# A change to a kernel

A Trainium2 kernel in raw Bass. Each change is traced through the code before it is run; then its result is given, and at the end why.

## The inputs

From the reference program:

~~~python
D_MODEL = 1024
BATCH = 1
SEQ = 512
DEPTH = 2
A_HEADS = 4
A_DK = 128
A_DV = 128
A_KD = A_HEADS * A_DK
A_WIDTH = A_HEADS * A_DV
A_CHUNK = 64
B_Q_HEADS = 8
B_KV_HEADS = 2
B_HEAD_DIM = 64
B_WIDTH = B_Q_HEADS * B_HEAD_DIM
B_KV_WIDTH = B_KV_HEADS * B_HEAD_DIM
WINDOW = 128
ROPE_DIM = B_HEAD_DIM // 4
ROPE_THETA = 500000.0
AB_IN_WIDTH = 2 * A_KD + 2 * A_WIDTH + B_WIDTH + 2 * B_KV_WIDTH
AB_OUT_WIDTH = A_WIDTH + B_WIDTH
POOL_WINDOWS = (2, 4, 8, 16)
POOL_GROUPS = 4
POOL_GROUP = D_MODEL // POOL_GROUPS
D_FF = 2816
CONV_WIDTH = 3
N_EVEN = (DEPTH + 1) // 2
N_ODD = DEPTH // 2
ALPHA = (2.0 * DEPTH) ** 0.25
BETA = (8.0 * DEPTH) ** -0.25
LN_EPS = 1e-5
RMS_EPS = 1e-6
F32 = jnp.float32
CTX_LEN = 256
GRID_W = 64
N_EVEN_2 = (DEPTH + 1) // 2
N_ODD_2 = DEPTH // 2
N_MOD = 6
EPS = 1e-6
MIX_WIDTH = D_MODEL
FOURIER_WIDTH = MIX_WIDTH // 2
FOURIER_GROUPS = 4
FOURIER_GROUP_DIM = FOURIER_WIDTH // FOURIER_GROUPS
GLA_HEADS = 4
GLA_DV = GLA_VAL_WIDTH // GLA_HEADS
def setup_inputs(seed=0):
    out = dict(first_inputs(seed))
    for name, value in second_inputs(seed + 1).items():
        if name != "x":
            out[name + "_2"] = value
    return out
def setup_inputs(seed=0):
    import zlib
    import numpy as np
    out = dict(_drawn_inputs(seed))
    spreads = {}
    factors = {'hgrn_norm_g': 8.0,
     'attn_sinks': 8.0,
     'pool_scale': 8.0,
     'ffn_conv_b': 8.0,
     'g_norm_mix_2': 3.739,
     'g_norm_ffn_2': 3.175,
     'g_norm_final_2': 2.723,
     'g_gla_out_2': 7.183,
     'g_q_2': 8.0,
     'g_k_2': 8.0,
     'b_ffn_conv_2': 3.739}
    for name, (base, spread) in spreads.items():
        noise = np.random.default_rng([zlib.crc32(name.encode()), seed]).standard_normal(out[name].shape)
        drawn = base * np.exp(spread * noise) if base else spread * noise
        out[name] = __import__('jax').numpy.asarray(drawn.astype(out[name].dtype))
    for name, factor in factors.items():
        out[name] = (out[name] * factor).astype(out[name].dtype)
    return out
~~~

## The kernel

This version passes the check below. Parts that the changes do not touch are left out, as marked.

~~~python
from contextlib import ExitStack, contextmanager
import numpy as np
import concourse.bass as bass
from concourse import mybir
F32 = mybir.dt.float32
F32R = mybir.dt.float32r
I32 = mybir.dt.int32
U8 = mybir.dt.uint8
ALU = mybir.AluOpType
ACT = mybir.ActivationFunctionType
AX = mybir.AxisListType
P = 128
D = 1024
KD = D // P
CTX, LAT = 256, 512
TALL = CTX + LAT
CHUNK = 128
LEVELS = 7
F_FF = 2816
# ... lines 20 to 25 stand in the diff
NEG = -1.0e30
TWO_PI = 2.0 * np.pi
LATS = slice(CTX, TALL)
HEAD_ORDER = [0, 2, 4, 6, 1, 3, 5, 7]
class Ticket:
    def __init__(self, counter, value, loop):
        self.counter, self.value, self.loop = counter, value, loop
class Counter:
    def __init__(self, name, sem):
        self.name, self.sem, self.value = name, sem, 0
class Loop:
    def __init__(self, index, count, strides):
        self.index, self.count, self.strides, self.closed = index, count, strides, False
class Program:
    def __init__(self, nc, ctx):
# ... lines 41 to 47 stand in the diff
        for t in tickets:
            if t is None:
                continue
            value = t.value
            if t.loop is not None and t.loop.closed:
                value += (t.loop.count - 1) * t.loop.strides.get(t.counter.name, 0)
            inside = t.loop is not None and not t.loop.closed
            key = (engine, t.counter.name, inside)
            if self.waited.get(key, -1) >= value:
                continue
            self.waited[key] = value
            if inside:
                value = self.engines[engine].snap(value + t.loop.index * t.loop.strides.get(t.counter.name, 0))
            due.append((t.counter.sem, value))
        for sem, value in due:
            self.engines[engine].wait_ge(sem, value)
    def previous(self, t):
        return Ticket(t.counter, t.value - t.loop.strides[t.counter.name], t.loop)
    def done(self, name, instruction, step=1):
        c = self.counters[name]
        instruction.then_inc(c.sem, step)
        c.value += step
        return Ticket(c, c.value, self.loop)
    def at(self, name):
        return Ticket(self.counters[name], self.counters[name].value, self.loop)
    def pe(self, instruction):
        return self.done("pe", instruction)
    def act(self, instruction):
        return self.done("act", instruction)
    def dve(self, instruction):
        return self.done("dve", instruction)
# ... lines 79 to 81 left out
    def repeat(self, count, **strides):
        start = {k: c.value for k, c in self.counters.items()}
        self.waited = {}
        with self.nc.Fori(0, count) as i:
            loop = self.loop = Loop(i, count, strides)
            yield i
        made = {k: c.value - start[k] for k, c in self.counters.items() if c.value != start[k]}
        assert made == strides, f"a pass of this loop adds {made}"
        loop.closed, self.loop, self.waited = True, None, {}
        for k, n in strides.items():
            self.counters[k].value += (count - 1) * n
class Kernel:
    def __init__(self, nc, ctx, ins, out):
        self.nc, self.ins, self.out = nc, ins, out
        self.p = Program(nc, ctx)
        self.slot = 0
# ... lines 98 to 100 left out
        sb = lambda name, shape, dt=F32: ctx.enter_context(nc.sbuf_tensor(name, shape, dt))
        self.x = sb("x", [P, KD, TALL])
        self.h_hi = sb("h_hi", [P, KD, TALL], F32R)
        self.h_lo = sb("h_lo", [P, KD, TALL], F32R)
# ... lines 105 to 107 left out
        self.ones = sb("ones", [P, P])
        self.ident = sb("ident", [P, P])
        self.mods1 = sb("mods1", [P, 2, NMOD])
        self.mods2 = sb("mods2", [P, 2, NMOD, 2])
        self.small = sb("small", [P, SMALL_COLS])
# ... lines 113 to 118 stand in the diff
        self.x_tile, self.sq_free, self.tmp_free = [None] * KD, [None, None], [None, None]
    def col(self, name, i=0, n=1):
        at = SMALL[name][0] + i
        return self.small[:, at:at + n]
    def load(self, dst, src, *after):
        p = self.p
        p.wait("sp", *after)
        return p.done("load", self.nc.sync.dma_start(dst, src), 16)
# ... lines 127 to 131 left out
    table, at = {}, 0
# ... lines 133 to 136 left out
SMALL, SMALL_COLS = _small_table()
# ... lines 138 to 140 left out
class Stream:
    def __init__(self, k, name, first, count, kt, hi, lo, tokens, token_major=False):
# ... lines 143 to 152 stand in the diff
        tile = n if isinstance(n, int) else k.nc.sync.snap(n + self.first)
        p.wait("sp", k.free_w[s])
        cols = self.kt * P
        return p.done(f"w{s}", k.nc.sync.dma_start(k.w_raw[s][:, 0:cols], self.dram(tile)), 16)
    def split(self, s, loaded):
        k, p = self.k, self.k.p
        cols = self.kt * P
        raw, hi, lo = (t[s][:, 0:cols] for t in (k.w_raw, k.w_hi, k.w_lo))
        p.wait("act", loaded, k.free_hl[s])
        high = p.act(k.nc.scalar.activation(hi, raw, ACT.Copy))
        p.wait("dve", high)
        low = p.dve(k.nc.vector.tensor_tensor(lo, raw, hi.bitcast(F32), ALU.subtract))
        k.free_w[s] = low
        return low
    def product(self, s, low, ps):
# ... lines 168 to 171 left out
        if self.token_major:
            first = 0 if self.tokens == TALL else CTX
# ... lines 174 to 179 left out
                                                stop=c == self.kt - 1 and n == 2)
        else:
# ... lines 182 to 187 stand in the diff
        k.free_hl[s] = product
        return product
    def step(self, n, s, consume, has_next, has_fetch):
        k, p = self.k, self.k.p
        ps = k.ps[:, 2 * s:2 * s + 2, :]
        product = self.product(s, self.low[s], ps)
        if has_next:
            self.low[1 - s] = self.split(1 - s, self.loaded[1 - s])
        if has_fetch:
# ... lines 197 to 202 stand in the diff
        self.loaded, self.low = [None, None], [None, None]
        s = self.s0 = k.slot
        self.loaded[s] = self.fetch(0, s)
        self.loaded[1 - s] = self.fetch(1, 1 - s) if self.count > 1 else None
        self.low[s] = self.split(s, self.loaded[s])
        self.loaded[s] = self.fetch(2, s) if self.count > 2 else None
    def run(self, consume, **strides):
# ... lines 210 to 215 stand in the diff
            for n in ns:
                self.step(n, s0 if n % 2 == 0 else 1 - s0, consume, n + 1 < count, n + 3 < count)
        passes = (count - 2 - 3) // 2
        if passes < 2:
            tiles(range(count))
# ... lines 221 to 237 stand in the diff
        self.load(self.small[:, :], ins["small"])
        self.load(self.ident[:, :], ins["ident"])
# ... lines 240 to 293 stand in the diff
        if block == 0:
            return self.mods1[:, layer, at]
        return self.mods2[:, layer, at, seg]
    def split(self, f, t0, tn, value, made):
        p, nc = self.p, self.nc
        hi, lo = self.h_hi[:, f, t0:t0 + tn], self.h_lo[:, f, t0:t0 + tn]
        p.wait("act", made)
        high = p.act(nc.scalar.activation(hi, value, ACT.Copy))
        p.wait("dve", high)
        return p.dve(nc.vector.tensor_tensor(lo, value, hi.bitcast(F32), ALU.subtract))
    def residual(self, block, layer, m, tokens, gate=None):
        x_ready = self.x_done
        def consume(n, s, ps, product):
            p, nc = self.p, self.nc
            p.wait("dve", product, x_ready if isinstance(n, int) else None)
# ... lines 309 to 317 left out
    def column_sum(self, src, t0, tn, bank, square):
        p, nc = self.p, self.nc
        p.wait("pe", self.ones_set, self.bank_free)
# ... lines 321 to 346 left out
        t0, tn = CTX, LAT
        mean = self.mean[:, 0:tn]
        summed = self.column_sum(self.x, t0, tn, 6, False)
        p.wait("dve", summed)
        p.wait("act", summed)
        made = self.bank_free = p.dve(nc.vector.tensor_scalar(mean, self.ps[:, 6, 0:tn], 1.0 / D, None, ALU.mult))
# ... lines 353 to 356 left out
        summed = self.column_sum(self.x, t0, tn, 7, True)
# ... lines 358 to 366 left out
    def modulate1(self, layer, m, plain=None):
        p, nc = self.p, self.nc
        for f in range(KD):
            x = self.x[:, f, LATS]
            h = self.tmp[f % 2][:, 0:LAT] if plain is None else plain[:, f, :]
            p.wait("act", self.x_tile[f], self.mods_made, self.tmp_free[f % 2], self.sq_free[f % 2])
# ... lines 373 to 381 left out
    def rms_modulate(self, layer, m, gain, tokens):
        p, nc = self.p, self.nc
        for t0, tn, bank in segments(tokens):
            gains = self.gain[:, bank, :]
            p.wait("dve", self.mods_made, self.gain_read)
            gained = p.dve(nc.vector.tensor_tensor(gains, self.mods2[:, layer, (m + 1) * KD:(m + 2) * KD, bank],
                                                   self.col(gain, layer * KD, KD), ALU.mult))
            summed = self.column_sum(self.x, t0, tn, 6 + bank, True)
            rstd = self.reciprocal_root(t0, tn, 6 + bank, summed, D, EPS)
            for f in range(KD):
# ... lines 392 to 394 left out
                p.wait("act", gained, scaled)
                made = p.act(nc.scalar.activation(h, h, ACT.Identity, scale=self.gain[:, bank, f:f + 1],
# ... lines 397 to 417 stand in the diff
                    return self.small[:, at + j:at + j + 1] if isinstance(j, int) else self.small[:, bass.ds(j + at, 1)]
                def bias(j, part):
                    at = base_b + layer * parts * FT + part * FT + half * FG
                    return self.small[:, at + j:at + j + 1] if isinstance(j, int) else self.small[:, bass.ds(j + at, 1)]
                def convolve(j, part, ps, product, kept):
                    out = conv[part]
                    shifts = ((2, 0), (1, 1), (0, 2)) if block == 0 else ((1, 0), (0, 1), (-1, 2))
                    p.wait("act", product, kept)
                    for t0, tn, bank in segments(tokens):
                        centre = next(tap for d, tap in shifts if d == 0)
                        first = p.act(nc.scalar.activation(out[:, t0:t0 + tn], ps[:, bank, 0:tn], ACT.Identity,
# ... lines 429 to 440 left out
                tall = slice(t_first, TALL)
                def consume(n, s, ps, product):
# ... lines 443 to 446 left out
                    if is_u:
                        made = convolve(j, 0, ps, product, up.kept.get("silu"))
                        p.wait("act", made, up.kept.get("gated"))
# ... lines 450 to 456 stand in the diff
                        made = convolve(j, 1, ps, product, up.kept.get("gated"))
                        p.wait("dve", made, up.kept["silu"], up.kept.get("low"))
                        gated = p.dve(nc.vector.tensor_tensor(g[:, tall], act[:, tall], conv[1][:, tall], ALU.mult))
                        read = made
                    else:
                        p.wait("dve", product, up.kept["silu"], up.kept.get("low"))
                        read = gated = p.dve(nc.vector.tensor_tensor(g[:, tall], act[:, tall], ps[:, 1, 0:LAT], ALU.mult))
# ... lines 464 to 467 left out
                    low = up.kept["low"] = p.dve(nc.vector.tensor_tensor(lo, g[:, tall], hi.bitcast(F32), ALU.subtract))
                    self.g_done = low
                    return (read,)
# ... lines 471 to 478 stand in the diff
        orig = up.step
        def step(n, s, c, has_next, has_fetch):
# ... lines 481 to 483 left out
        up.step = step
        up.run(consume, act=conv + 2, dve=2 * conv + 2)
    def keep(self, dst, tokens, scale=1.0, func=ACT.Copy):
        t_first = TALL - tokens
        def consume(n, s, ps, product):
            p, nc = self.p, self.nc
            p.wait("act", product, self.z_free if isinstance(n, int) else None)
            for t0, tn, bank in segments(tokens):
                at = dst[:, n if isinstance(n, int) else bass.ds(n, 1), t0 - t_first:t0 - t_first + tn]
                if not isinstance(n, int):
                    at = at.rearrange("p o t -> p (o t)")
                self.z_done = p.act(nc.scalar.activation(at, ps[:, bank, 0:tn], func, scale=scale))
            return (self.z_done,)
        return consume
    def keep_token_major(self, dst, tokens, n0=0):
        tiles = tokens // P
        def consume(n, s, ps, product):
            p, nc = self.p, self.nc
            p.wait("act", product, self.z_free)
            for b in range((tiles + 3) // 4):
                m = min(4, tiles - 4 * b)
                self.z_done = p.act(nc.scalar.activation(
                    dst[:, 4 * b:4 * b + m, (n0 + n) * P:(n0 + n + 1) * P],
                    ps[:, b, 0:m * P].rearrange("p (t f) -> p t f", f=P), ACT.Copy))
            return (self.z_done,)
        return consume
    def straight(self, name, first, count, kt, hi, lo, tokens, consume, token_major=False, **strides):
        st = Stream(self, name, first, count, kt, hi, lo, tokens, token_major)
        st.start(self.h_done)
        st.run(consume, **strides)
# ... lines 514 to 516 left out
        read = ready
# ... lines 518 to 541 left out
    def load_masks(self, masks, name, att, after):
# ... lines 543 to 545 left out
        loaded = self.load(wide, self.ins[name], after)
        p.wait("pool", loaded)
# ... lines 548 to 553 left out
        last = None
# ... lines 555 to 568 left out
    def even_mixer1(self):
        p, nc, ins = self.p, self.nc, self.ins
        self.z_free = None
# ... lines 572 to 583 stand in the diff
            self.straight("out1", 0, KD, KD, self.h_hi, self.h_lo, LAT, self.residual(0, 0, 2, LAT), dve=2)
    def hgrn(self, ins, z, v, z_done):
        p, nc = self.p, self.nc
        H, NC = 4, LAT // CHUNK
        W = H * LAT
        with ExitStack() as ctx:
            sb = lambda name, shape, dt=F32: ctx.enter_context(nc.sbuf_tensor(name, shape, dt))
            flat = lambda a, i: a[:, i:i + H, :].rearrange("p h t -> p (h t)")
            q, f, gate = flat(z, 0), flat(z, 4), flat(z, 8)
            k = sb("hk", [P, W])
# ... lines 594 to 602 stand in the diff
            loaded, zeroed = self.load_masks(masks, "masks1", att, None)
            raw, e, prob, one_less = (lb[:, i * H:(i + 1) * H] for i in range(4))
            p.wait("dve", self.consts)
            made = p.dve(nc.vector.tensor_tensor(e, self.col("lb_raw", 0, H), self.col("lb_raw", 0, H), ALU.subtract))
            p.wait("act", made, z_done)
# ... lines 608 to 616 left out
            p.wait("dve", z_done)
# ... lines 618 to 704 left out
        summed = self.sq_free[n % 2] = p.pe(nc.tensor.matmul(self.ps[:, bank, 0:tn], self.ones[:, :], t, start=True, stop=True))
# ... lines 706 to 713 left out
    def transposes(self, dst, src, units, made):
        p, nc = self.p, self.nc
        for b0 in range(0, len(units), 8):
            pair = (b0 // 8) % 2
            group = units[b0:b0 + 8]
            p.wait("pe", made, self.att_free[pair])
            rows_n = group[0][0].stop - group[0][0].start
            for i, (rows, cols) in enumerate(group):
                last = nc.tensor.matmul(self.ps[:, 4 + 2 * pair + i // 4, (i % 4) * P:(i % 4) * P + rows_n], src[rows, cols],
                                        self.ident[rows, rows], is_transpose=True, start=True, stop=True)
            last = p.pe(last)
            p.wait("act", last)
            n = len(group)
            got = self.ps[:, 4 + 2 * pair:6 + 2 * pair, :].rearrange("p b (i t) -> p (b i) t", t=P)[:, 0:n, 0:rows_n]
            self.att_free[pair] = self.evicted = p.act(nc.scalar.activation(dst[:, b0:b0 + n, 0:rows_n], got, ACT.Copy))
        return last
    def window_attention(self, ins, z, zk, v, z_done):
        p, nc = self.p, self.nc
        NB, QT, NQ = LAT // P, 4, 8
        with ExitStack() as ctx:
# ... lines 734 to 738 left out
            kk = sb("kk1", [P, 2, LAT])
            mask = sb("wmask", [P, 2 * P])
# ... lines 741 to 747 stand in the diff
            p.wait("dve", loaded, self.h_done)
            made = p.dve(nc.vector.tensor_copy(ang[:, :], pos_i[:, :]))
# ... lines 750 to 769 left out
            for j in range(QT + 1):
                x = z[:, 12 + j, :] if j < QT else zk[:, 0, :]
                bank = 4 + j % 2
                p.wait("pe", loaded, z_done, rotated[j - 2] if j > 1 else self.h_done)
# ... lines 774 to 847 left out
    def pool_mixer(self, layer):
        p, nc, ins = self.p, self.nc, self.ins
        with ExitStack() as ctx:
# ... lines 851 to 856 left out
            gated = p.dve(nc.vector.tensor_tensor(gate[:, :], self.mods1[:, layer, 2 * KD:3 * KD], self.col("pool_scale", 0, KD), ALU.mult))
            p.wait("dve", self.h_done, loaded)
# ... lines 859 to 880 left out
    def even_mixer2(self):
        p, nc, ins = self.p, self.nc, self.ins
# ... lines 883 to 906 stand in the diff
        done = None
        for g in range(4):
            p.wait("pe", loaded, z_done, done, self.att_free[0], self.att_free[1])
            for t in range(TALL // P):
                last = nc.tensor.matmul(self.ps[:, 4 + t // 2, (t % 2) * 256:(t % 2) * 256 + 256],
# ... lines 912 to 918 stand in the diff
                nt = tn // P
                for part in range(2):
# ... lines 921 to 923 left out
                                                stop=part == 1 and t == nt - 1)
            got = p.pe(last)
# ... lines 926 to 932 stand in the diff
        p, nc, ins = self.p, self.nc, self.ins
        T, H, NC = TALL, 4, TALL // CHUNK
        W = 2 * T
        with ExitStack() as ctx:
            sb = lambda name, shape, dt=F32: ctx.enter_context(nc.sbuf_tensor(name, shape, dt))
            flat = lambda i, n: z[:, i:i + n, :].rearrange("p h t -> p (h t)")
# ... lines 939 to 941 left out
            att = sb("gatt", [P, H * NC, P])
# ... lines 943 to 953 stand in the diff
            made = p.dve(nc.vector.tensor_scalar(q, q, 0.125, None, ALU.mult))
            free = made
            sums = []
            for d in range(2):
                p.wait("pe", loaded, free, self.h_done)
# ... lines 959 to 1055 left out
            for h in range(H):
# ... lines 1057 to 1067 left out
                for t0, tn, bank in segments(T):
# ... lines 1069 to 1078 left out
                    p.wait("dve", silu)
# ... lines 1080 to 1083 left out
    def attention(self):
        p, nc, ins = self.p, self.nc, self.ins
        T, NH, NKV, NT = TALL, 8, 2, LAT // P
        NS = T // P
        with ExitStack() as ctx:
# ... lines 1089 to 1097 left out
            self.load(cos[:, :], ins["cos2"], self.h_done)
            self.load(sin[:, :], ins["sin2"])
# ... lines 1100 to 1107 stand in the diff
                x, gain = (k[:, j, :], self.col("gk")) if j < NKV else (q[:, j - NKV, :], self.col("gq"))
                parts = [(t0, tn) for t0, tn, _ in segments(T)] if j < NKV else [(0, LAT)]
                for t0, tn in parts:
# ... lines 1111 to 1116 left out
                    if tn == LAT:
                        p.wait("pe", normed, loaded, rs_free if j else None)
                        got = p.pe(nc.tensor.matmul(self.ps[:, 6, :], rot[:, :], xs, start=True, stop=True))
                        p.wait("dve", got, loaded, roped)
# ... lines 1121 to 1123 left out
                        ready = roped = p.dve(nc.vector.tensor_tensor(xs, xs, turned[:, :], ALU.add))
# ... lines 1125 to 1176 left out
    def final_norm(self):
        p, nc = self.p, self.nc
        summed = self.column_sum(self.x, CTX, LAT, 6, True)
        rstd = self.reciprocal_root(CTX, LAT, 6, summed, D, EPS)
        p.wait("dve", rstd)
        for f in range(KD):
            x = self.x[:, f, LATS]
            made = p.dve(nc.vector.scalar_tensor_tensor(x, x, self.col("gfin", f), self.rstd[:, LATS], ALU.mult, ALU.mult))
            p.wait("sp", made)
            stored = p.done("store", nc.sync.dma_start(self.out[:, f, :], x), 16)
        p.wait("sp", stored)
def build(nc, ins, out):
    with ExitStack() as ctx:
# ... lines 1190 to 1209 stand in the diff
        k.rms_modulate(0, 3, "gffn", TALL)
        k.ffn(1, 0, TALL)
# ... lines 1212 to 1253 left out
    r, col = np.meshgrid(np.arange(LAT // 64), np.arange(64), indexing="ij")
# ... lines 1255 to 1258 left out
    per = np.zeros(64, np.float32)
# ... lines 1260 to 1262 left out
def tiles(w, pad=None):
    rows, cols = w.shape
    return w.reshape(rows // P, P, cols // P, P).transpose(2, 1, 0, 3).reshape(cols // P, P, (rows // P) * P)
def columns(a):
    return np.moveaxis(a.reshape(*a.shape[:-1], a.shape[-1] // P, P), -1, 0).reshape(P, -1)
def layout(inputs):
# ... lines 1269 to 1274 left out
    parts = {
# ... lines 1276 to 1282 left out
        "cb2": columns(g["b_ffn_conv_2"]), "inv_freq": c["inv_freq"],
        "sinks": np.broadcast_to(g["attn_sinks"][:, HEAD_ORDER], (P, 8)),
# ... lines 1285 to 1292 stand in the diff
    a["pool"] = np.concatenate([tiles(g["pool_w"][0, i]) for i in range(4)])
    for name, up, down in (("0", g["ffn_w_up"], g["ffn_w_down"]), ("1", g["w_ffn_up_2"], g["w_ffn_down_2"])):
        for layer in range(2):
# ... lines 1296 to 1303 left out
    a["qkv"] = tiles(g["w_qkv_2"][0])
# ... lines 1305 to 1311 left out
    ins = {n: nc.dram_tensor(f"in_{n}", v.shape, mybir.dt.from_np(v.dtype), kind="ExternalInput").ap()
           for n, v in arrays.items()}
# ... lines 1314 to 1317 left out
~~~

## The check

Each version is built for the chip and then run in the instruction-level simulator with its race detector on. The run must end, and the outputs must be finite and agree with the reference within bounds. A version can fail by a data race, a semaphore race, a deadlock, NaN or inf, wrong values, a read of memory that it has not written, or a refusal by the build. The simulator fills memory that was never written with NaN and refuses most reads of bytes that still belong to an earlier tile.

## Change 1, to the kernel above

~~~diff
--- before.py
+++ after.py
@@ -20,6 +20,9 @@
 FT = F_FF // P
 FG = FT // 2
 NMOD = 6 * KD
+JW = 192
+JOBS = 6 * D // JW
+SEG_OF = {1: 0, 2: 1}
 BANK = 512
 ALPHA = 4.0 ** 0.25
 LN_EPS, RMS_EPS, EPS = 1e-5, 1e-6, 1e-6
@@ -41,7 +44,7 @@
         self.nc, self.loop, self.waited = nc, None, {}
         self.engines = {"pe": nc.tensor, "act": nc.scalar, "dve": nc.vector, "pool": nc.gpsimd, "sp": nc.sync}
         self.counters = {}
-        for name in ("pe", "act", "dve", "pool", "w0", "w1", "m0", "m1", "load", "store", "early"):
+        for name in ("pe", "act", "dve", "pool", "w0", "w1", "m0", "m1", "load", "store", "r0", "r1", "turn"):
             self.counters[name] = Counter(name, ctx.enter_context(nc.semaphore(f"done_{name}")))
     def wait(self, engine, *tickets):
         due = []
@@ -113,6 +116,11 @@
         self.mean = sb("mean", [P, LAT])
         self.rstd = sb("rstd", [P, TALL])
         self.gain = sb("gain", [P, 2, KD])
+        self.c_act = sb("c_act", [P, 3 * KD])
+        self.turn = sb("turn", [NMOD, 2, P])
+        self.rows = nc.dram_tensor("mod_rows", (4, 2, 6 * D), F32, kind="Internal").ap()
+        self.modulations_done = []
+        self.turn_read = self.columns_read = None
         self.tmp = [sb(f"tmp{i}", [P, LAT]) for i in range(2)]
         self.ps = ctx.enter_context(nc.psum_tensor("ps", [P, 8, BANK], F32))
         self.x_done = self.h_done = self.gain_read = self.bank_free = self.mods_made = None
@@ -143,10 +151,17 @@
         self.k, self.source, self.first, self.count, self.kt = k, k.ins[name], first, count, kt
         self.hi, self.lo, self.tokens, self.token_major = hi, lo, tokens, token_major
         self.kept = {}
+        self.jobs = None
     def dram(self, n):
         if isinstance(n, int):
             return self.source[n + self.first, :, :]
         return self.source[bass.ds(n, 1), :, :].rearrange("o p c -> (o p) c")
+    def host(self, jobs):
+        self.jobs, self.job0, self.pending = jobs, 1 if self.count > KD else 0, False
+        jobs.start(self.k.slot if self.job0 == 0 else 1 - self.k.slot)
+        return self
+    def hosted(self, n):
+        return not isinstance(n, int) or self.job0 <= n < self.job0 + self.jobs.count
     def fetch(self, n, where):
         k, p = self.k, self.k.p
         s = where
@@ -182,6 +197,7 @@
             for c in range(self.kt):
                 for n, (a, b) in enumerate(((wh, self.hi), (wh, self.lo), (wl, self.hi))):
                     for t0, tn, bank in segments(self.tokens):
+                        t0 -= TALL - b.shape[2]
                         last = nc.tensor.matmul(ps[:, bank, 0:tn], a[:, c, :], b[:, c, t0:t0 + tn],
                                                 start=c == 0 and n == 0, stop=c == self.kt - 1 and n == 2)
         product = p.pe(last)
@@ -197,6 +213,13 @@
             self.loaded[1 - s] = self.fetch(n + 3, 1 - s)
         k.free_ps[s] = list(consume(n, s, ps, product))
         self.ready = ()
+        if self.jobs is not None:
+            j = n - self.job0
+            if self.pending:
+                self.jobs.reduce(j - 1, 1 - s)
+            self.pending = self.hosted(n)
+            if self.pending:
+                self.jobs.compute(j, s)
     def start(self, *ready):
         k = self.k
         self.ready = ready
@@ -210,6 +233,10 @@
         k, p = self.k, self.k.p
         s0, count = self.s0, self.count
         total = {"pe": 2, "act": 2, "dve": 2, "w0": 16, "w1": 16}
+        if self.jobs is not None:
+            nv = len(self.jobs.vectors)
+            for name, n in (("pe", 2), ("act", 2), ("dve", 2 * nv * KD), ("m0", 16), ("m1", 16), ("r0", 16), ("r1", 16)):
+                total[name] = total.get(name, 0) + n
         for name, n in strides.items():
             total[name] = total.get(name, 0) + n
         def tiles(ns):
@@ -221,17 +248,93 @@
         else:
             tiles(range(2))
             with p.repeat(passes, **total) as i:
-                carry = lambda t: Ticket(t.counter, t.value, p.loop)
+                carry = lambda t: t and Ticket(t.counter, t.value, p.loop)
                 k.free_hl = [carry(t) for t in k.free_hl]
                 k.free_w = [carry(t) for t in k.free_w]
                 k.free_ps = [[carry(t) for t in ts] for ts in k.free_ps]
                 self.low = [carry(t) for t in self.low]
                 self.loaded = [carry(t) for t in self.loaded]
                 self.kept = {name: carry(t) for name, t in self.kept.items()}
+                if self.jobs is not None:
+                    self.jobs.kept = {name: carry(t) for name, t in self.jobs.kept.items()}
+                    self.jobs.made = carry(self.jobs.made)
                 for u in range(2):
                     self.step(i * 2 + (2 + u), s0 if u == 0 else 1 - s0, consume, True, True)
             tiles(range(2 + 2 * passes, count))
+        if self.jobs is not None:
+            if self.pending:
+                self.jobs.reduce(count - 1 - self.job0, s0 if count % 2 else 1 - s0)
+            k.modulations_done = self.jobs.read_all()
         k.slot = s0 if count % 2 == 0 else 1 - s0
+class Space:
+    def __init__(self, k, ctx, name):
+        sb = lambda n, shape: ctx.enter_context(k.nc.sbuf_tensor(f"{n}_{name}", shape, F32))
+        self.k = k
+        self.raw = [sb(f"m_raw{s}", [P, KD, JW]) for s in range(2)]
+        self.acc = [sb(f"m_acc{s}", [P, 2, JW]) for s in range(2)]
+        self.row = [sb(f"m_row{s}", [1, 2, JW]) for s in range(2)]
+class Modulations:
+    def __init__(self, space, block, layer, first, count, vectors):
+        k = space.k
+        self.k, self.block, self.layer, self.first, self.count, self.vectors = k, block, layer, first, count, vectors
+        nv = len(vectors)
+        self.raw = space.raw
+        self.acc, self.row = ([t[:, 0:nv, :] for t in ts] for ts in (space.acc, space.row))
+        self.kept = {"stored0": k.p.at("r0"), "stored1": k.p.at("r1")}
+        self.after = list(k.modulations_done)
+    def fetch(self, j, s, *after):
+        k, p = self.k, self.k.p
+        first = (self.layer * JOBS) + self.first
+        src = k.ins["ada_w" if self.block == 0 else "w_mod"]
+        if isinstance(j, int):
+            at = src[first + j, :, :]
+        else:
+            at = src[bass.ds(k.nc.sync.snap(j + first), 1), :, :].rearrange("o p c -> (o p) c")
+        p.wait("sp", *after)
+        self.kept[f"loaded{s}"] = p.done(f"m{s}", k.nc.sync.dma_start(
+            self.raw[s][:, :, :].rearrange("p k n -> p (k n)"), at), 16)
+    def start(self, s0, *after):
+        self.fetch(0, s0, *self.after, *after)
+        self.fetch(1, 1 - s0)
+    def compute(self, j, s):
+        k, p, nc = self.k, self.k.p, self.k.nc
+        static = isinstance(j, int)
+        p.wait("dve", self.kept[f"loaded{s}"], self.kept[f"stored{s}"], k.c_done if static else None)
+        made = [None] * len(self.vectors)
+        for kk in range(KD):
+            for i, v in enumerate(self.vectors):
+                c = k.c_act[:, v * KD + kk:v * KD + kk + 1]
+                w, acc = self.raw[s][:, kk, :], self.acc[s][:, i, :]
+                if kk == 0:
+                    made[i] = p.dve(nc.vector.tensor_scalar(acc, w, c, None, ALU.mult))
+                else:
+                    p.wait("dve", made[i])
+                    made[i] = p.dve(nc.vector.scalar_tensor_tensor(acc, w, c, acc, ALU.mult, ALU.add))
+        self.made = made[-1]
+        if not static or j + 2 < self.count:
+            self.fetch(j + 2, s, self.made)
+    def reduce(self, j, s):
+        k, p, nc = self.k, self.k.p, self.k.nc
+        p.wait("pe", self.made, self.kept[f"stored{s}"], k.ones_set if isinstance(j, int) else None)
+        for i in range(len(self.vectors)):
+            last = nc.tensor.matmul(k.ps[0:1, 4 + s, i * JW:(i + 1) * JW], k.ones[:, 0:1], self.acc[s][:, i, :],
+                                    start=True, stop=True)
+        summed = p.pe(last)
+        p.wait("act", summed, self.kept[f"stored{s}"])
+        n = len(self.vectors) * JW
+        row = self.row[s][:, :, :].rearrange("p v n -> p (v n)")
+        read = p.act(nc.scalar.activation(row, k.ps[0:1, 4 + s, 0:n], ACT.Copy))
+        rows = k.rows[self.block * 2 + self.layer, :, :].rearrange("v (j n) -> v j n", n=JW)[0:len(self.vectors)]
+        if isinstance(j, int):
+            out = rows[:, self.first + j, :]
+        else:
+            out = rows[:, bass.ds(nc.gpsimd.snap(j + self.first), 1), :].rearrange("v o n -> v (o n)")
+        p.wait("pool", read)
+        self.kept[f"stored{s}"] = p.done(
+            f"r{s}", nc.gpsimd.dma_start(out.unsqueeze(0), self.row[s][:, :, :]), 16)
+        self.stores = [self.kept["stored0"], self.kept["stored1"]]
+    def read_all(self):
+        return [self.made, *self.stores]
 class Stages(Kernel):
     def constants(self):
         p, nc, ins = self.p, self.nc, self.ins
@@ -240,54 +343,43 @@
         self.load(self.x[:, :, LATS], ins["x"])
         self.consts = self.load(self.x[:, :, 0:CTX], ins["ctx"])
         self.ones_set = p.pool(nc.gpsimd.memset(self.ones[:, :], 1.0))
-    def conditioning(self, ctx):
-        p, nc = self.p, self.nc
-        per = 4
-        raw = [ctx.enter_context(nc.sbuf_tensor(f"m_raw{i}", [P, per, KD, P], F32)) for i in range(2)]
-        c = ctx.enter_context(nc.sbuf_tensor("c_act", [P, 3, KD], F32))
+    def condition_start(self):
+        p, nc = self.p, self.nc
         p.wait("act", self.consts)
-        silu = p.act(nc.scalar.activation(c[:, :, :].rearrange("p a k -> p (a k)"), self.col("c1", 0, 24), ACT.Silu))
-        p.wait("pe", silu)
-        state = {"read": [None, None], "freed": [None, None]}
-        for block, (name, ncol, c0) in enumerate((("ada_w", 1, 0), ("w_mod", 2, 1))):
-            src = self.ins[name]
-            loads = 2 * NMOD // per
-            mods = (self.mods1 if block == 0 else self.mods2)
-            flat = mods[:, :, :].rearrange("p l m -> p (l m)") if block == 0 else \
-                mods[:, :, :, :].rearrange("p l m c -> p (l m) c")
-            def one(n, s):
-                if not isinstance(n, int):
-                    n = nc.sync.snap(n)
-                p.wait("sp", state["read"][s])
-                at = src[n, :, :] if isinstance(n, int) else src[bass.ds(n, 1), :, :].rearrange("o p c -> (o p) c")
-                loaded = p.done(f"m{s}", nc.sync.dma_start(raw[s][:, :, :, :].rearrange("p f k n -> p (f k n)"), at), 16)
-                p.wait("pe", loaded, state["freed"][s])
-                for f in range(per):
-                    for kk in range(KD):
-                        last = nc.tensor.matmul(self.ps[:, s, f * ncol:(f + 1) * ncol], raw[s][:, f, kk, :],
-                                                c[:, c0:c0 + ncol, kk], start=kk == 0, stop=kk == KD - 1)
-                product = state["read"][s] = p.pe(last)
-                p.wait("dve", product)
-                where = slice(n * per, (n + 1) * per) if isinstance(n, int) else bass.ds(n * per, per)
-                bias = self.small[:, SMALL["ada_b" if block == 0 else "mod_b"][0]:][:, where]
-                acc = self.ps[:, s, 0:per * ncol]
-                if block == 0:
-                    made = nc.vector.tensor_tensor(flat[:, where], acc, bias, ALU.add)
-                else:
-                    made = nc.vector.tensor_tensor(flat[:, where, :], acc.rearrange("p (f c) -> p f c", c=2),
-                                                   bias.unsqueeze(2).to_broadcast([P, per, 2]), ALU.add)
-                state["freed"][s] = p.dve(made)
-            one(0, 0)
-            one(1, 1)
-            with p.repeat(loads // 2 - 1, pe=2, dve=2, m0=16, m1=16) as i:
-                state = {key: [Ticket(t.counter, t.value, p.loop) for t in ts] for key, ts in state.items()}
-                for u in range(2):
-                    one(i * 2 + (2 + u), u)
-            self.mods_made = state["freed"][1]
-            p.wait("dve", self.mods_made)
-            for m in (KD, 4 * KD):
-                part = mods[:, :, m:m + KD] if block == 0 else mods[:, :, m:m + KD, :].rearrange("p l m c -> p l (m c)")
-                self.mods_made = p.dve(nc.vector.tensor_scalar(part, part, 1.0, None, ALU.add))
+        self.c_done = p.act(nc.scalar.activation(self.c_act[:, :], self.col("c1", 0, 3 * KD), ACT.Silu))
+        with ExitStack() as ctx:
+            jobs = Modulations(Space(self, ctx, "start"), 0, 0, 0, JOBS // 2 - 1, [0])
+            jobs.start(0)
+            for n in range(jobs.count):
+                jobs.compute(n, n % 2)
+                jobs.reduce(n, n % 2)
+            self.modulations_done = jobs.read_all()
+        self.columns_of(0, 0, [0], 0, 2 * KD)
+    def columns_of(self, block, layer, vectors, f0, f1):
+        p, nc = self.p, self.nc
+        n, nv = f1 - f0, len(vectors)
+        turn, mods = self.turn, self.mods1 if block == 0 else self.mods2
+        rows = self.rows[block * 2 + layer, :, :].rearrange("v (f c) -> v f c", c=P)
+        for v in range(nv):
+            p.wait("sp", *self.modulations_done, self.turn_read)
+            loaded = p.done("turn", nc.sync.dma_start(turn[0:n, v, :], rows[v, f0:f1, :]), 16)
+        p.wait("pe", loaded, self.columns_read)
+        for v in range(nv):
+            last = nc.tensor.matmul(self.ps[:, 7, v * n:(v + 1) * n], turn[0:n, v, :], self.ident[0:n, 0:n],
+                                    is_transpose=True, start=True, stop=True)
+        self.turn_read = p.pe(last)
+        p.wait("dve", self.turn_read, self.consts)
+        bias = self.col("ada_b" if block == 0 else "mod_b", layer * NMOD + f0, n)
+        for v in range(nv):
+            out = mods[:, layer, f0:f1] if block == 0 else mods[:, layer, f0:f1, SEG_OF[vectors[v]]]
+            made = p.dve(nc.vector.tensor_tensor(out, self.ps[:, 7, v * n:(v + 1) * n], bias, ALU.add))
+        self.columns_read = self.mods_made = made
+        p.wait("dve", made)
+        for m in (KD, 4 * KD):
+            if f0 <= m < f1:
+                for v in range(nv):
+                    out = mods[:, layer, m:m + KD] if block == 0 else mods[:, layer, m:m + KD, SEG_OF[vectors[v]]]
+                    self.mods_made = p.dve(nc.vector.tensor_scalar(out, out, 1.0, None, ALU.add))
     def mod(self, block, layer, m, f, seg=1):
         at = m * KD + f if isinstance(f, int) else f + m * KD
         at = slice(at, at + 1) if isinstance(at, int) else bass.ds(at, 1)
@@ -397,21 +489,24 @@
                                                   bias=self.mod(1, layer, m, f, seg=bank)))
                 self.h_done = self.tmp_free[f % 2] = self.split(f, t0, tn, h, made)
         self.gain_read = made
-    def ffn(self, block, layer, tokens):
+    def ffn(self, block, layer, tokens, hosting=None):
         p, nc = self.p, self.nc
         with ExitStack() as ctx:
             sb = lambda name, shape, dt=F32: ctx.enter_context(nc.sbuf_tensor(f"{name}_{block}{layer}", shape, dt))
-            t_first = 0 if tokens == TALL else CTX
-            g_hi, g_lo = sb("g_hi", [P, FG, TALL], F32R), sb("g_lo", [P, FG, TALL], F32R)
+            t_first = TALL - tokens
+            g_hi, g_lo = sb("g_hi", [P, FG, tokens], F32R), sb("g_lo", [P, FG, tokens], F32R)
             conv = [sb("conv_u", [P, TALL]), sb("conv_v", [P, TALL])]
             act = sb("silu_u", [P, TALL])
             g = sb("gated", [P, TALL])
+            self.job_space = Space(self, ctx, f"{block}{layer}") if hosting else None
             cw, cb, parts = ("fcw", "fcb", 1) if block == 0 else ("cw2", "cb2", 2)
             base_w, base_b = SMALL[cw][0], SMALL[cb][0]
             down_done = self.h_done
             for half in range(2):
                 up = Stream(self, f"up{block}{layer}", half * 2 * FG, 2 * FG, KD, self.h_hi, self.h_lo, tokens)
                 up.start(self.h_done)
+                if hosting:
+                    up.host(hosting.pop(0)(self.job_space))
                 def taps(j, part, tap):
                     width = parts * 3 * FT
                     at = base_w + layer * width + (part * 3 + tap) * FT + half * FG
@@ -450,7 +545,7 @@
                         up.kept["silu"] = p.act(nc.scalar.activation(act[:, tall], conv[0][:, tall], ACT.Silu))
                         return (made,)
                     where = j if isinstance(j, int) else bass.ds(j, 1)
-                    hi, lo = g_hi[:, where, tall], g_lo[:, where, tall]
+                    hi, lo = g_hi[:, where, :], g_lo[:, where, :]
                     if not isinstance(j, int):
                         hi, lo = hi.rearrange("p o t -> p (o t)"), lo.rearrange("p o t -> p (o t)")
                     if block == 1:
@@ -471,8 +566,12 @@
                 self.run_pairs(up, consume, block, tokens)
                 down = Stream(self, f"down{block}{layer}", half * KD, KD, FG, g_hi, g_lo, tokens)
                 down.start(self.g_done)
+                if hosting:
+                    down.host(hosting.pop(0)(self.job_space))
                 down.run(self.residual(block, layer, 5, tokens))
                 down_done = self.free_hl[1 - self.slot]
+                if half == 1 and hosting:
+                    hosting.pop(0)()
     def run_pairs(self, up, consume, block, tokens):
         n_seg = len(segments(tokens))
         conv = n_seg * (1 if block == 0 else 2)
@@ -572,12 +671,19 @@
         NC = LAT // CHUNK
         with ExitStack() as ctx:
             sb = lambda name, shape, dt=F32: ctx.enter_context(nc.sbuf_tensor(name, shape, dt))
-            z = sb("z1", [P, 16, LAT])
-            zk = sb("zk1", [P, 1, LAT])
+            z = sb("z1", [P, 22, LAT])
             v = sb("v1", [P, NC, 5 * P])
-            self.straight("in1", 0, 16, KD, self.h_hi, self.h_lo, LAT, self.keep(z, LAT), act=2)
-            self.straight("in1", 16, 1, KD, self.h_hi, self.h_lo, LAT, self.keep(zk, LAT))
-            self.straight("in1", 17, 5, KD, self.h_hi, self.h_lo, LAT, self.keep_token_major(v, LAT), token_major=True)
+            with ExitStack() as inner:
+                st = Stream(self, "in1", 0, 22, KD, self.h_hi, self.h_lo, LAT)
+                st.start(self.h_done)
+                st.host(Modulations(Space(self, inner, "in1"), 0, 0, JOBS // 2 - 1, JOBS // 2 + 1, [0]))
+                st.run(self.keep(z, LAT), act=2)
+                self.columns_of(0, 0, [0], 2 * KD, NMOD)
+            for f in range(5):
+                units = [(slice(0, P), slice(t * P, (t + 1) * P)) for t in range(NC)]
+                self.transposes(v[:, :, f * P:(f + 1) * P], z[:, 17 + f, :], units, self.z_done)
+            self.z_done = self.evicted
+            zk = z[:, 16:17, :]
             z_done = self.z_done
             self.hgrn(ins, z, v, z_done)
             self.window_attention(ins, z, zk, v, z_done)
@@ -594,9 +700,9 @@
             b = sb("hb", [P, W])
             comb = sb("hcomb", [P, W])
             att = sb("hatt", [P, H * NC, P])
-            kd_t = sb("hkdt", [P, H * NC, P])
+            kd_t = flat(z, 18).rearrange("p (n c) -> p n c", c=P)
             state = f.rearrange("p (h c v) -> p h c v", h=H, c=NC)
-            reset = sb("hreset", [P, LAT])
+            reset = self.mean
             masks = sb("hmasks", [P, LEVELS + 1, P], U8)
             lb = sb("hlb", [P, 4 * H])
             loaded = self.load(reset[:, :], ins["reset1"])
@@ -741,7 +847,7 @@
             s = sb("scores1", [P, NQ, 2 * P])
             pt = sb("probs1t", [P, 2 * NQ, P])
             m, rs, es = sb("wm", [P, NQ]), sb("wrs", [P, NQ]), sb("wes", [P, NQ])
-            o = sb("wo", [P, QT, LAT])
+            o = z[:, 8:12, :]
             self.load(rot[:, :, :], ins["rot1"], self.h_done)
             self.load(mask[:, :], ins["wmask"])
             loaded = self.load(pos_i[:, :], ins["positions"].to_broadcast([P, LAT]))
@@ -883,24 +989,28 @@
         T = TALL
         with ExitStack() as ctx:
             sb = lambda name, shape, dt=F32: ctx.enter_context(nc.sbuf_tensor(name, shape, dt))
+            v = sb("v2", [P, T // P, 4 * P])
             z = sb("z2", [P, 9, T])
-            v = sb("v2", [P, T // P, 4 * P])
-            self.z_free = self.h_done
-            self.straight("in2", 0, 9, KD, self.h_hi, self.h_lo, T, self.keep(z, T), act=4)
-            self.straight("in2", 9, 4, KD, self.h_hi, self.h_lo, T, self.keep_token_major(v, T), token_major=True)
             with ExitStack() as inner:
-                u = inner.enter_context(nc.sbuf_tensor("u2", [P, 4, T], F32))
-                self.straight("in2", 13, 4, KD, self.h_hi, self.h_lo, T, self.keep(u, T))
-                self.fourier(inner, u, self.z_done)
+                more = inner.enter_context(nc.sbuf_tensor("z2more", [P, 8, T], F32))
+                self.z_free = self.h_done
+                self.straight("in2", 0, 9, KD, self.h_hi, self.h_lo, T, self.keep(z, T), act=4)
+                self.straight("in2", 9, 8, KD, self.h_hi, self.h_lo, T, self.keep(more, T), act=4)
+                z_done = self.z_done
+                for f in range(4):
+                    units = [(slice(0, P), slice(t * P, (t + 1) * P)) for t in range(T // P)]
+                    self.transposes(v[:, :, f * P:(f + 1) * P], more[:, f, :], units, z_done)
+                self.z_free = self.evicted
+                self.fourier(inner, more, z_done)
             self.gla(z, v)
             self.straight("out2", 0, KD, KD, self.h_hi, self.h_lo, T, self.residual(1, 0, 2, T), dve=4)
-    def fourier(self, ctx, u, z_done):
+    def fourier(self, ctx, more, z_done):
         p, nc, ins = self.p, self.nc, self.ins
         sb = lambda name, shape, dt=F32: ctx.enter_context(nc.sbuf_tensor(name, shape, dt))
         feat = sb("dft_f", [P, 2 * P])
         lat, con = sb("dft_lat", [P, 2, LAT // P, LAT]), sb("dft_ctx", [P, 2, CTX // P, CTX])
-        a = sb("dft_a", [P, TALL // P, 2 * P])
-        f = sb("dft_o", [P, TALL])
+        a = more[:, 0:2, :].rearrange("p k t -> p (k t)").rearrange("p (t c) -> p t c", c=2 * P)
+        f, u = more[:, 2, :], more[:, 4:8, :]
         self.load(feat[:, :], ins["dft_f"], self.z_free)
         self.load(lat[:, :, :, :], ins["dft_lat"])
         loaded = self.load(con[:, :, :, :], ins["dft_ctx"])
@@ -912,7 +1022,7 @@
                                         u[:, g, t * P:(t + 1) * P], feat[:, :], start=True, stop=True)
             got = p.pe(last)
             p.wait("act", got, done)
-            rows = p.act(nc.scalar.activation(a[:, :, :], self.ps[:, 4:7, :].rearrange("p b (i c) -> p (b i) c", c=2 * P), ACT.Copy))
+            rows = p.act(nc.scalar.activation(a, self.ps[:, 4:7, :].rearrange("p b (i c) -> p (b i) c", c=2 * P), ACT.Copy))
             p.wait("pe", rows)
             for t0, tn, bank in segments(TALL):
                 basis = con if bank == 0 else lat
@@ -926,7 +1036,7 @@
             p.wait("act", got, done)
             p.act(nc.scalar.activation(f[:, 0:CTX], self.ps[:, 4, 0:CTX], ACT.Copy))
             made = p.act(nc.scalar.activation(f[:, CTX:TALL], self.ps[:, 5, 0:LAT], ACT.Copy))
-            done = self.split(g, 0, TALL, f[:, :], made)
+            done = self.split(g, 0, TALL, f, made)
         self.h_done = done
         self.att_free = [done, done]
     def gla(self, z, v):
@@ -943,11 +1053,11 @@
             kd_t = [sb(f"gkdt{d}", [P, 2 * NC, P]) for d in range(2)]
             masks = sb("gmasks", [P, 2 * LEVELS + 1, P], U8)
             reset = sb("greset", [P, T])
-            wg = sb("gwg", [16, 4, P])
+            wg = self.tmp[0][0:16, :].rearrange("p (f c) -> p f c", c=P)
             ends = sb("gends", [P, 2, 2 * NC])
             loga = comb
             start = self.h_done
-            self.load(wg[:, :, :], ins["w_gate"], start)
+            self.load(wg, ins["w_gate"], start)
             self.load(reset[:, :], ins["reset2"])
             loaded, zeroed = self.load_masks(masks, "masks2", att, start)
             p.wait("dve", start)
@@ -1100,8 +1210,13 @@
             loaded = self.load(rot[:, :], ins["rot2"])
             self.straight("qkv", 0, 8, KD, self.h_hi, self.h_lo, LAT, self.keep(q, LAT), act=2)
             self.straight("qkv", 8, 2, KD, self.h_hi, self.h_lo, T, self.keep(k, T), act=4)
-            self.straight("qkv", 10, 2, KD, self.h_hi, self.h_lo, T, self.keep_token_major(v, T), token_major=True)
+            vf = s[:, 0, 0:2, :]
+            self.straight("qkv", 10, 2, KD, self.h_hi, self.h_lo, T, self.keep(vf, T))
             z_done = self.z_done
+            for f in range(2):
+                units = [(slice(0, P), slice(t * P, (t + 1) * P)) for t in range(NS)]
+                self.transposes(v[:, :, f * P:(f + 1) * P], vf[:, f, :], units, z_done)
+            z_done = self.evicted
             h_read = self.free_hl[1 - self.slot]
             roped = None
             for j in range(NKV + NH):
@@ -1190,20 +1305,30 @@
         k = Stages(nc, ctx, ins, out)
         k.att_free, k.rstd_free, k.z_free = [None, None], None, None
         k.constants()
-        with ExitStack() as early:
-            k.conditioning(early)
+        k.condition_start()
         k.x_tile = [k.consts] * KD
         k.x_done = k.consts
         k.modulate1(0, 0)
         k.even_mixer1()
         k.layer_norm(0)
         k.modulate1(0, 3)
-        k.ffn(0, 0, LAT)
+        half = JOBS // 2
+        k.ffn(0, 0, LAT, [
+            lambda space: Modulations(space, 0, 1, 0, half + 1, [0]),
+            lambda space: Modulations(space, 1, 0, 0, KD, [1, 2]),
+            lambda space: Modulations(space, 0, 1, half - 1, half + 1, [0]),
+            lambda space: Modulations(space, 1, 0, KD, KD, [1, 2]),
+            lambda: k.columns_of(0, 1, [0], 0, NMOD)])
         k.layer_norm(1)
         k.pool_mixer(1)
         k.layer_norm(2)
         k.modulate1(1, 3)
-        k.ffn(0, 1, LAT)
+        k.ffn(0, 1, LAT, [
+            lambda space: Modulations(space, 1, 1, 0, half + 1, [1, 2]),
+            lambda space: Modulations(space, 1, 0, 2 * KD, KD, [1, 2]),
+            lambda space: Modulations(space, 1, 1, half - 1, half + 1, [1, 2]),
+            lambda space: Modulations(space, 1, 0, 3 * KD, KD, [1, 2]),
+            lambda: (k.columns_of(1, 0, [1, 2], 0, NMOD), k.columns_of(1, 1, [1, 2], 0, NMOD))])
         k.layer_norm(3)
         k.rms_modulate(0, 0, "gmix", TALL)
         k.even_mixer2()
@@ -1285,8 +1410,8 @@
     }
     a["small"] = np.concatenate([parts[n] for n in SMALL], 1)
     for name, w in (("ada_w", g["ada_w"]), ("w_mod", g["w_mod_2"])):
-        t = np.concatenate([tiles(w[0]), tiles(w[1])])
-        a[name] = t.reshape(-1, 4, P, D).transpose(0, 2, 1, 3).reshape(-1, P, 4 * D)
+        t = w.reshape(2, KD, P, JOBS, JW).transpose(0, 3, 2, 1, 4).reshape(2 * JOBS, P, KD * JW)
+        a[name] = np.concatenate([t, np.zeros((2, P, KD * JW), np.float32)])
     w = g["ab_w_in"][0]
     a["in1"] = tiles(np.concatenate([w[:, 0:1024], w[:, 1536:2048], w[:, 2048:2816], w[:, 1024:1536]], 1))
     a["out1"] = tiles(g["ab_w_out"][0])
~~~

### Trace

1. Hunks in order.
- Constants: JW=192, JOBS=6*1024/192=32, SEG_OF.
- Semaphores: "early" goes; "r0", "r1", "turn" come.
- Kernel: SBUF `c_act`, `turn` [48,2,128]; DRAM `mod_rows` (4,2,6144).
- Stream: `host`, `hosted`, `t0 -= TALL - b.shape[2]`, job calls in `step`, totals and carries in `run`.
- `Space` and `Modulations`: raw, acc and row pairs, PSUM bank 4+s, DMA in on sp (m0/m1), DMA out on pool (r0/r1).
- `condition_start`, `columns_of` (bank 7) replace `conditioning`.
- ffn: g_hi/g_lo sized by `tokens`; hosting.
- even_mixer1: one 22-tile stream, transposes, `zk` a view; hgrn reuses z 18..21 and `mean`; window attention puts `o` in z 8..11.
- even_mixer2, fourier, gla, attention: feature-major v with transposes, and reused buffers.
- build and layout: hosting lists, weights in jobs, two zero pads.

2. Layout of jobs. `w.reshape(2, KD, P, JOBS, JW)` takes row kk*128+p, column j*192+n, and becomes [layer, j, p, kk, n]. `fetch` reads `src[layer*32+first+j]` into raw[p, kk, n]. `c_act[:, v*KD+kk]` is silu of c at kk*128+p. The sum over partitions through `ones[:, 0:1]` finishes the product. The old code used `c[:, a, k]` with a outer, so the flat index agrees.

3. `condition_start`: count = 15, first 0, vectors [0]. Job j uses slot j%2; `fetch(j+2)` runs while j+2<15. It makes 15*192 = 2880 columns, and `columns_of(0,0,[0],0,16)` needs 2048. The in1 hosting has first = 15, count 17: 15..31. Its columns 16..48 span 2048..6143, covered by jobs 10..31. The first ten jobs of that span were stored at the start and waited on at `columns_of(0,0,[0],0,16)` by sp, which waits `modulations_done` = made and both stores. Closed.

4. Does `reduce` protect row and acc? `compute` at slot s waits `kept[stored s]`, whose DMA came after the act copy, after the matmul. So acc, PSUM bank 4+s and row are free. At first use `k.p.at("r0")` gives value 0 or the current one. The matmul into bank 4+s waits stored too. Row output: row [1,nv,192]; `out.unsqueeze(0)` is [1,nv,192]. Width nv*192 = 384 fits a bank.

5. Do stores on one semaphore overlap? r0's next store follows `stored0` through compute, so one DMA per semaphore is in flight. For m0: `fetch(j+2, s)` waits `made` at slot s, which waited `loaded s`. One in flight. "turn": with nv=2 two DMAs on "turn" are issued, and `p.wait("pe", loaded)` waits for the last value, the full total. The second issue is preceded only by waits already met. A total of both is a full count, so it is sound. The next `columns_of` waits `turn_read`, after loaded.

6. The loop totals. With 22 tiles in in1: passes = (22-2-3)//2 = 8; tiles 2..17 in the loop, 18..21 after. job0 = 1 as 22>8; jobs.count 17, hosted n = 1..17. In the loop each pass: step n=2+2i, pending True from n=1, reduces j-1 = n-2, computes n-1. At u=0: s=s0, `reduce(j-1, 1-s)`. Jobs start at `1 - k.slot`, with k.slot = s0 at that point; n=1 uses slot 1-s0, job 0. Consistent. Loop computes jobs 1..16 and always fetches j+2: up to 18, while count is 17: jobs 17 and 18. src index 0*32+15+18 = 33, inside 66. For layer 1, first 15: 32+15+18 = 65, the last of 66 rows. Inside. n=18: reduces j-1=16 at 1-s, not hosted, pending False. The count matches.
Per pass: pe 2, act 2, dve 2*nv*8, m 16 each, r 16 each. Stream itself pe 2, act 2, dve 2, plus act=2 for keep over LAT (one segment each). Matches.

7. Two overrun fetches in flight at the end: m0/m1 writing jobs 17, 18 into raw. `fetch(j+2)` of job 15 and 16 in the loop. `read_all` returns made and the stores only, not `loaded`. The `Space` is freed on leaving `inner`. Who waits for those two loads before the bytes are given to hgrn's buffers? In even_mixer1, `columns_of` runs inside `inner`, its sp waiting on `modulations_done` and `turn_read`. A wait on m0 comes later only if another Modulations starts: its compute waits its own `loaded`, a higher m0 value. hgrn then allocates buffers such as `hk` over `m_raw` and writes after `z_done`-type tickets. Are the DMAs ordered before? sp issue is not completion order, as the Trainium skill's DMA page states that DMAs through one engine are not ordered. Which later events imply it? None printed.

8. Does the overrun really occur? In `compute`: `if not static or j + 2 < self.count: self.fetch(j + 2, s, self.made)`. In the loop j is an expression, so static False. The last pass i=7: n=16, j=15, fetch 17; n=17, j=16, fetch 18. It does occur. Nothing computes them, since n=18 is not hosted. The pads in `layout` admit the overrun reads on purpose; the row count is safe, but the destination is not waited for.

9. What lands in those bytes? Each load is 128*6144 B = 786 KB, about 2 µs or more. After it is issued, the in1 stream still runs tiles 18..21, each 24 matmuls of 512 columns, then `columns_of` and 20 transposes. A race detector works by ordering, not time. hgrn allocates `hk`, `hb`, `hcomb`, `hatt` at W=2048 floats = 8 KiB; m_raw is 6 KiB a slot. Since z and v stay outside `inner`, the space of `Space` is the next allocated in hgrn, so `hk` and its neighbours overlap m_raw0 and m_raw1. The writers of `hk` and `hb` there follow z_done.

10. Could a later sp wait supply order? `reset` is now `self.mean`, loaded with `self.load(reset[:, :], ...)` with no wait shown; that is on "load". `load_masks` and others on "load". The semaphore m0 is waited only in `compute`. In ffn(0,0), `jobs.start` fetches into a new Space, again on m0 with older loads possibly unfinished. Both loads on m0 are unordered unless sp waits the first; the wait needs the full sum, so the total still covers both.

11. Does the ffn show the same overrun? up: 22 tiles, job count 17, same overrun into raw; next Modulations in the same Space starts with `fetch(0, s0, *self.after, *after)` into raw while the stray load is perhaps in flight. `self.after` = made and stores. Down: count 8, passes (8-2-3)//2 = 1 <2, so all static, no overrun. After up's stray load to raw[s], down's `fetch(0, s0)` writes the same raw bytes on the same semaphore, with nothing between them. A write-write race of two DMAs there as well. Is it possible that the simulator orders DMAs on one queue? The skill's rule says each issuing engine's completion is not FIFO and that the same queue does not order writes; the full semaphore total covers both finishing, but the final contents depend on order.

12. Remaining places. `transposes` banks 4..7: `att_free` is [None, None] in mixer 1; its first writes to banks 4..5 follow the hosted act reads of bank 4+s. pe waits `z_done`, an act ticket of tile 21, issued after reduce's act copy at n=18; act is FIFO and the ticket counts completions, so closed. Bank 7: DVE read at `columns_read`; each of these transposes calls (units only 4) has a single group, in pair 0, bank 4. Closed. In mixer 2, 6 units use pair 0 only; `fourier` waits att_free. `t0 -= TALL - b.shape[2]`: h_hi gives 0, g_hi with LAT gives 256, so t0 256 becomes 0. Correct. kd_t in z 18..21 overwrites v's source after transposes; its writers wait lines left out.

13. `turn` with transposes: src [n,128], identity [n,n], out [128,n]; nv=2, n=48: 96 columns. Legal. `modulate1(0, 0)` reads m=0,1 only, served by columns 0..15. `wg` in `tmp[0]` is loaded after h_done, which postdates the last rms_modulate. No fault there.

14. Weighing. The printed lines leave the two overrun DMAs of the in1 stream without any wait before `Space` is released and before hgrn's buffers take their bytes; the ffn repeats the pattern with a second DMA into the same raw tile. The values are likely right in a timed run, since the loads have long landed, so the fault should appear as a reported unordered access. A semaphore race on m0 by two outstanding loads is the nearer alternative, and a pass remains possible if some unseen wait orders them. Forecast: a data race over `m_raw`.

Verdict before the run: it fails with a data race (chance of passing: 30 in 100).

### Result

The version passed the check.

## Why change 1 passed

A near version failed with a semaphore race:

~~~text
SemaphoreRace: PE (I-1081) waits for semaphore $108 done_load >= 96, which can be met by SP (I-1079) (incremented it to 96) and also by SP (I-1123) (incremented it to 128): on hardware the wait may pass after either.
~~~

From that version to this one:

~~~diff
--- before.py
+++ after.py
@@ -45,5 +45,5 @@
         self.engines = {"pe": nc.tensor, "act": nc.scalar, "dve": nc.vector, "pool": nc.gpsimd, "sp": nc.sync}
         self.counters = {}
-        for name in ("pe", "act", "dve", "pool", "w0", "w1", "m0", "m1", "load", "store", "r0", "r1"):
+        for name in ("pe", "act", "dve", "pool", "w0", "w1", "m0", "m1", "load", "store", "r0", "r1", "turn"):
             self.counters[name] = Counter(name, ctx.enter_context(nc.semaphore(f"done_{name}")))
     def wait(self, engine, *tickets):
@@ -363,5 +363,5 @@
         for v in range(nv):
             p.wait("sp", *self.modulations_done, self.turn_read)
-            loaded = p.done("load", nc.sync.dma_start(turn[0:n, v, :], rows[v, f0:f1, :]), 16)
+            loaded = p.done("turn", nc.sync.dma_start(turn[0:n, v, :], rows[v, f0:f1, :]), 16)
         p.wait("pe", loaded, self.columns_read)
         for v in range(nv):
~~~

The place easiest to break is the new DMA into `turn` in `columns_of`. The rule is in the message: a wait must not be reachable by another increment that nothing orders after it or after the increments it counts. In the near version that DMA counted on "load". `constants` makes four loads (64), and the first and second `columns_of` bring the count to 80 and 96. The second call's PE wait is `done_load >= 96`, as in the message. sp then goes on into `hgrn`: `self.load(reset[:, :], ins["reset1"])` passes no ticket and would bring 112; the mask load passes `None` and would bring 128, the named I-1123. Neither waits for PE or for the load that brings 96.

`p.done("turn", ...)` closes it. The next DMA on "turn" in a later call follows `p.wait("sp", *self.modulations_done, self.turn_read)`, and `turn_read` is the PE product issued after the PE wait for `loaded`. With two vectors, both DMAs precede one wait for their full total.

The overrun loads of jobs 17 and 18 are likely covered by the weight fetch of tile 21, issued at n=18 on the same sp queue. All have 128 partitions, so k=16. The Trainium skill's DMA page says each engine's semaphore write lands after all its earlier writes. `z_done` follows that fetch through `split` and `product`.

On a chip. No chip run of this version is shown, and a pass in the simulator leaves that open.

The trace in hindsight. Step 7 went wrong: "Which later events imply it? None printed." It looked only for a wait on m0 and took "sp issue is not completion order" as no order at all. The page's counterexample is a later k=1 DMA after one with k=16; here both use all 16 engines. In `run`, `n + 3 < count` is true at n=18 (21 < 22), so `fetch` of tile 21 is issued after the job loads of n=16 and n=17, and its full count is waited on before the last `z_done`. Step 9 listed tiles 18..21 and did not ask what they fetch.

Step 11 is false too. `down.start` runs before `down.host`, and its `p.wait("sp", k.free_w[s])` includes the `low` of up's tile 21, so sp issues the new `raw` load only after that tile's weights landed. The passing version still has the overrun fetches, but these chains order them. Step 8's "the destination is not waited for" falls with step 7. Step 10's "older loads possibly unfinished" is false too: the next stream's weight fetches wait on `k.free_w`, which follows tile 21 of in1, so sp reaches the ffn's `jobs.start` after those loads landed. Step 3 miscounted: of jobs 10..31 only the five jobs 10..14, not ten, were stored at the start; its conclusion stands. Step 5 closed "turn" correctly.

To carry over. When a DMA seems to have no wait, look for a later DMA on the same queue that uses the same engines and whose full count is waited on. When a new DMA joins a shared counter, check that later increments on that counter are ordered after its wait or after the increments that this wait counts.
